# A change to a kernel

A Trainium2 kernel in raw Bass. Each change is traced through the code before it is run; then its result is given, and at the end why.

## The inputs

From the reference program:

~~~python
D_MODEL = 1024
BATCH = 1
SEQ = 512
DEPTH = 1
N_HEADS_A = 8
HEAD_DIM_A = 64
ROT_DIM = HEAD_DIM_A // 4
ROPE_THETA = 500000.0
N_HEADS_IDX = 8
HEAD_DIM_IDX = 64
TOPK_MAX = 256
Q_BLOCK = 128
N_HEADS_R = 4
HEAD_DIM_RK = 128
HEAD_DIM_RV = 256
RET_CHUNK = 128
RET_THETA = 10000.0
D_FF = 2816
NORM_EPS = 1e-6
NEG = -1e30
SPLIT_SIZES = (
    N_HEADS_A * HEAD_DIM_A,
    N_HEADS_A * HEAD_DIM_A,
    N_HEADS_A * HEAD_DIM_A,
    N_HEADS_IDX * HEAD_DIM_IDX,
    HEAD_DIM_IDX,
    N_HEADS_IDX,
    N_HEADS_R * HEAD_DIM_RK,
    N_HEADS_R * HEAD_DIM_RK,
    N_HEADS_R * HEAD_DIM_RV,
    N_HEADS_R * HEAD_DIM_RV,
    D_MODEL,
    D_MODEL,
)
D_IN = sum(SPLIT_SIZES)
D_MIX = D_MODEL
NSA_HEADS = 8
NSA_KV_GROUPS = 2
NSA_HEAD_DIM = 64
NSA_HPG = NSA_HEADS // NSA_KV_GROUPS
CMP_BLOCK = 32
CMP_STRIDE = 16
CMP_HIDDEN = 256
SLC_BLOCK = 64
SLC_TOPK = 8
WINDOW = 512
FORCE_SCORE = 1e4
GLA_HEADS = 4
GLA_DK = 64
GLA_DV = 128
GLA_GATE_RANK = 16
GLA_TAU = 16.0
def setup_inputs(seed=0):
    out = dict(first_inputs(seed))
    for name, value in second_inputs(seed + 1).items():
        if name != "x":
            out[name + "_2"] = value
    return out
def setup_inputs(seed=0):
    import zlib
    import numpy as np
    out = dict(_drawn_inputs(seed))
    spreads = {}
    factors = {'b_ada': 4.107,
     'norm1_w': 7.286,
     'gn_w': 8.0,
     'norm2_w': 7.428,
     'nsa_q_norm_2': 8.0,
     'nsa_k_norm_2': 8.0,
     'cmp_pos_k_2': 8.0,
     'cmp_pos_v_2': 2.724,
     'gla_b_gate_2': 2.895,
     'conv_b_2': 4.06,
     'gla_out_norm_2': 2.957}
    for name, (base, spread) in spreads.items():
        noise = np.random.default_rng([zlib.crc32(name.encode()), seed]).standard_normal(out[name].shape)
        drawn = base * np.exp(spread * noise) if base else spread * noise
        out[name] = __import__('jax').numpy.asarray(drawn.astype(out[name].dtype))
    for name, factor in factors.items():
        out[name] = (out[name] * factor).astype(out[name].dtype)
    return out
~~~

## The kernel

This version passes the check below. Parts that the changes do not touch are left out, as marked.

~~~python
import numpy as np
import concourse.bass as bass
from concourse import mybir
from contextlib import ExitStack
S, D, P, T = 512, 1024, 128, 4
FF = 2816
NEG = -1e30
GONE = -3e38
def const_columns():
    f = np.float32
    p = np.arange(P)
    tri = np.where(p[None, :] <= p[:, None], 0.0, NEG)
# ... lines 13 to 19 left out
    after = (same & (p[:, None] > p[None, :])).astype(f)
# ... lines 21 to 49 left out
def weight_plan():
    plan = []
    def block(key, w, rows, cols, kt=2, first=0, among=None, start=0):
        for j, k in enumerate(range(first, first + rows, kt)):
            plan.append((key, j, w, k, min(kt, first + rows - k), cols))
            if among and j >= start:
                plan.append(among.pop(0))
    def ada(groups, kt):
        return [(f"ada{g}", k, "w_ada", k, kt, [(g * 1024, 1024)]) for g in groups for k in range(0, 8, kt)]
    def w_in(names, among=None):
        at = {"ik": 2048, "iq": 1536, "qa": 0, "ka": 512, "va": 1024, "qr": 2120, "kr": 2632, "vr0": 3144, "vr1": 3656,
              "gr0": 4168, "gr1": 4680, "ga0": 5192, "ga1": 5704, "gb0": 6216, "gb1": 6728}
        for n in names.split():
            block(n, "w_in", 8, [(at[n], 72 if n == "ik" else 512)], 8 if n == "ik" else 2, among=among)
    plan += [("ada01", k, ("w_ada", "w_ada"), 0, 8, [(P * k, P), (D + P * k, P)]) for k in range(8)]
    w_in("ik iq qr kr vr0 vr1 qa ka va gr0 gr1")
    w_in("ga0 ga1 gb0 gb1", ada((2, 3), 1))
    for n in (0, 1):
        block(f"ap{n}", "w_attn_proj", 4, [(512 * n, 512)])
    among = ada((4,), 1)
    for n in (0, 1):
        block(f"rp{n}", "w_ret_proj", 8, [(512 * n, 512)], among=among, start=1 - n)
    for n in (0, 1):
        block(f"wo{n}", "w_out", 8, [(512 * n, 512)], among=among)
    among = ada((5,), 1)
    for j in range(11):
        for c in range(4):
            plan.append((f"up{j}", c, ("w_ffn_gate", "w_ffn_up"), 2 * c, 2, [(256 * j, 256), (256 * j, 256)]))
            if j > 1 and among:
                plan.append(among.pop(0))
# ... lines 80 to 90 left out
    for j in range(11):
        block(f"2up{j}", ("w_up_2", "w_up_2"), 8, [(256 * j, 256), (FF + 256 * j, 256)])
# ... lines 93 to 96 left out
NR, NH, NP = 4, 4, 8
SEVEN = ("dn", "2dn")
GROUPS = [("7", 0), ("7", 1), ("1", 0), ("1", 1), ("7", 2), ("1", 2)] + [(z, u) for z in "25634" for u in range(3)]
# ... lines 100 to 123 stand in the diff
    def mark(self, *events):
        self.n += 1
        for ev in events:
            assert self.known or ev not in self.at, ev
            assert not self.known or self.at[ev] == self.n, ev
            self.at[ev] = self.n
        return self.sem, 1
    def of(self, event):
        return self.sem, (self.at[event] if self.known else 1)
    def now(self):
        return self.sem, self.n
    def settle(self):
        self.n, self.known = 0, True
class On:
    def __init__(self, eng):
        self.eng, self.seen = eng, {}
    def wait_ge(self, sem, value):
        if value > self.seen.get(sem.name, 0):
            self.seen[sem.name] = value
            self.eng.wait_ge(sem, value)
# ... lines 144 to 149 left out
class Weave:
    def __init__(self, ticks, begin):
        self.ticks, self.begin, self.k, self.due, self.sides = ticks, begin, 0, [], []
    def steps(self, name):
        while self.k < len(self.ticks) and self.ticks[self.k][0] == name:
            self.begin(self.k)
            yield self.ticks[self.k][1]
            self.k += 1
            self.run(self.k)
            for entry in list(self.sides):
                if self.k % entry[1] == 0 and next(entry[0], "end") == "end":
                    self.sides.remove(entry)
    def run(self, upto):
        while ready := [x for x in self.due if x[0] <= upto]:
            self.due.remove(ready[0])
            ready[0][1]()
    def after(self, n, f):
        self.due.append((self.k + n, f))
    def beside(self, side, every=1):
        self.sides.append([side, every])
    def settle(self):
        self.run(1 << 30)
    def finish(self):
        self.settle()
        for entry in list(self.sides):
            for _ in entry[0]:
                self.settle()
            self.sides.remove(entry)
        self.settle()
def schedule(chunks):
    place = {(c[0], c[1]): i for i, c in enumerate(chunks)}
    ticks = []
# ... lines 182 to 190 left out
    def up(prefix):
# ... lines 192 to 199 left out
    for key in "qr kr vr0 vr1 qa ka va".split():
# ... lines 201 to 206 left out
    tile("ga0", ["ga0"], 4, 2)
    for key in "ga1 gb0".split():
        tok(key, 4)
    tile("gb1", ["gb1"], 4, 2)
# ... lines 211 to 213 left out
    for key in ("rp1", "wo0", "wo1"):
# ... lines 215 to 227 left out
    sums = {i for i, c in enumerate(chunks) if c[0].startswith("ada")}
    ring = place["2ck", 0]
    plain = [i for i in range(ring) if i not in sums]
    rank = {i: n for n, i in enumerate(plain)}
    avail, at, slot, before = [(v, None) for v in range(NH)], NP, {}, {}
    hi_at, done, load_at = ([[] for _ in range(len(ticks) + 2)] for _ in range(3))
    lows, used, load = [], set(range(NP)), NP + NR
    for k, (name, what, i, last) in enumerate(ticks):
        if k and name == "up" and ticks[k - 1][0] == "wo1":
            avail += [(v, place["wo1", 1]) for v in (NH, NH + 1)]
        if k and name == "2wg" and ticks[k - 1][0] == "2wn":
            avail += [(v, place["2wn1", 1]) for v in (NH, NH + 1)]
        here = max(n for n, p in enumerate(plain) if p <= i)
# ... lines 241 to 243 left out
        while at < ring and at - NR in used:
            if at in sums:
                done[k].append(at)
                used.add(at)
            elif at in rank:
                while avail and avail[0][0] >= NH and not (place["up0", 0] <= at < place["2kv", 0] or at >= place["2up0", 0]):
                    avail.pop(0)
# ... lines 251 to 255 left out
                slot[at], before[at] = avail.pop(0)
                hi_at[k].append(at)
                if at > i:
                    lows.append(at)
                else:
                    done[k].append(at)
                    used.add(at)
            at += 1
        assert i not in rank or i in slot, (name, what)
        if last and i in rank:
            avail.append((slot[i], i))
        while load < ring and load - NR in used:
            load_at[k].append(load)
            load += 1
    assert at == ring
    return place, ticks, hi_at, done, load_at, slot, before
def program(nc, x_in, cst_in, prm_in, bc_in, brow_in, wst, down_in, out):
    f32, f32r = mybir.dt.float32, mybir.dt.float32r
    ALU, ACT, AX = mybir.AluOpType, mybir.ActivationFunctionType, mybir.AxisListType
    MUL, ADD, SUB, MAX, MIN = ALU.mult, ALU.add, ALU.subtract, ALU.max, ALU.min
    CO, NCST = offsets([(k, v.shape[1]) for k, v in const_columns().items()])
# ... lines 277 to 283 stand in the diff
        offs.append(offs[-1] + P * n * (c[2] is not None))
    ctx = ExitStack()
    with ctx:
        def sb(name, shape, dt=f32):
            return ctx.enter_context(nc.sbuf_tensor(name, shape, dt))
        def sem(name):
            return ctx.enter_context(nc.semaphore(name))
# ... lines 291 to 300 left out
        X = sb("X", [P, T, D])
# ... lines 302 to 305 left out
        CST = sb("CST", [P, NCST])
# ... lines 307 to 310 left out
        ST = sb("ST", [P, 640])
# ... lines 312 to 314 left out
        sums_dram = nc.dram_tensor("sums_dram", (len(SEVEN), 4, 11, P, 512), f32, kind="Internal").ap()
        bank = [ctx.enter_context(nc.psum_tensor(f"bank{i}", [P, 512], f32)) for i in range(8)]
        dense, small = Count(sem("s_dense")), Count(sem("s_small"))
        w_hi, act = Count(sem("s_w_hi")), Count(sem("s_act"))
        w_lo, dve = Count(sem("s_w_lo")), Count(sem("s_dve"))
        pool = Count(sem("s_pool"))
        counts = (dense, small, w_hi, act, w_lo, dve, pool)
        s_raw = [sem(f"s_raw{i}") for i in range(NR)]
# ... lines 323 to 329 stand in the diff
        def C(name, a=0, n=None):
            o, w = CO[name]
            return CST[:, o + a:o + (w if n is None else a + n)]
# ... lines 333 to 343 left out
        def stream(i):
# ... lines 345 to 347 left out
            n = SEVEN.index(key[:-1])
            w = down_in[n].rearrange("(k p) n -> p k n", p=P)
            if key[-1] in SUMMED:
                kept = sums_dram[n, SUMMED.index(key[-1])].rearrange("a p c -> p a c")
# ... lines 352 to 354 left out
        def part_of_raw(i):
            to = raw[:, i % NR, 0:widths[i]]
            return to.rearrange("p (k n) -> p k n", k=2) if chunks[i][2] is None and widths[i] == 1024 else to
# ... lines 358 to 362 left out
        def last_sum(g):
            return dve.of(("sum", max(i for i, c in enumerate(chunks) if c[0] == f"ada{g}")))
# ... lines 365 to 415 left out
        LEAST, SUMS = ST[:, 576:592], ST[:, 592:608]
# ... lines 417 to 421 left out
        SGR = [A(11264 + 512 * i, 512) for i in range(4)]
# ... lines 423 to 436 left out
        TN = [A(7264 + 512 * i, 512) for i in range(4)]
# ... lines 438 to 441 left out
        FULL = {n: CST[:, o0 + 1024 * i:o0 + 1024 * i + 1024].rearrange("p (l g n) -> p l g n", l=16, g=2) for i, n in enumerate("kv")}
        SR = [A(9312 + 256 * i, 256).rearrange("p (j v) -> p j v", j=2) for i in range(4)]
        AT = CST[:, o0 + 1024:o0 + 1536]
        TL = A(1632, 512)
# ... lines 446 to 461 left out
        SUMT = CST[:, o0:o0 + 2048]
        SUMMED = "6547"
        BANKS = {z: b for zs, b in (("74", (4, 5)), ("16", (6, 7)), ("2", (0, 1)), ("53", (2, 3))) for z in zs}
        PART = {"1": 0, "5": 0, "7": 1, "6": 1, "2": 2, "3": 2, "4": 3}
        BLOCK = {"dn": "up", "2dn": "2up"}
# ... lines 467 to 476 stand in the diff
            i = LEFT_IN[n]
            if i > 4:
                return [LEFTS[:, o:o + 1024] for o in (2048 * i - 6144, 2048 * i - 5120)]
            return [EF[:, 0:1024] if i == 0 else h[:, 2 * i - 2:2 * i, :].rearrange("p a s -> p (a s)") for EF, h in ((EHF, Hh), (ELF, Hl))]
        def left(z, p, r):
            a = 256 * (p % 4) + 128 * r
            return [x[:, a:a + 128] for x in split_left(GROUPS.index((z, p // 4)))]
        def left_ready(key, n):
# ... lines 485 to 488 left out
            return dve.of((BLOCK[key], "act", 2 * last + 1) if z in "24" else (key, "left sum", z, u))
        def left_free(key, n):
            if LEFT_IN[n] > 4:
                return dve.of((key, "left", 19))
# ... lines 493 to 501 left out
        class Attention:
            def __init__(self, tag, branches, scr, pt, tbank, vbanks, both):
                self.tag, self.scr, self.pt, self.sbanks, self.tbank, self.vbanks, self.both = tag, scr, pt, [4, 5], tbank, vbanks, both
                self.units = [(i, hps, br) for i, sets in enumerate((((0, 1, 2, 3),), ((0, 1), (2, 3)), ((0,), (1,), (2,), (3,)), ((0,), (1,), (2,), (3,))))
                              for hps in sets for br in branches]
                self.first, self.last = branches[0], branches[-1]
                self.base = [sum(2 * len(hps) for _, hps, _ in self.units[:u]) % 16 for u in range(len(self.units))]
# ... lines 509 to 515 left out
        def tensor_program(e, on):
            w = Weave(ticks, lambda k: None)
# ... lines 518 to 532 left out
            def turn(b, srcs, ready, event):
# ... lines 534 to 537 left out
                x.then_inc(*small.mark(event))
# ... lines 539 to 582 left out
            def column_sum(g, b):
# ... lines 584 to 588 left out
                x.then_inc(*small.mark(("summed", g)))
                free[b] = dve.of(("mod", g))
            def row_sum(g, banks):
# ... lines 592 to 596 left out
                x.then_inc(*small.mark(("summed", g)))
# ... lines 598 to 670 left out
            def index():
                for _ in range(12):
                    yield
                for i in (1, 2, 3):
                    n = (i + 1) * P
                    for hps in {1: ((0, 1, 2, 3),), 2: ((0, 1), (2, 3)), 3: ((0,), (1,), (2, 3))}[i]:
                        on.wait_ge(*act.of(("iq", "T", i)))
                        on.wait_ge(*dve.of(("ik", "T")))
                        for b in {index_bank(i, hp, j)[0] for hp in hps for j in (0, 1)}:
                            claim(b)
                        for hp in hps:
                            for j in (0, 1):
                                r = half(j)
                                b, o = index_bank(i, hp, j)
                                x = mm(bank[b][:, o:o + n], iqT[r, hp, tok(i)], ikT[r, 0:n], True, True)
                                x.then_inc(*small.mark(("index", i, 2 * hp + j)))
                                free[b] = act.of(("relu", i, 2 * hp + j))
                        for _ in hps:
                            yield
                            yield
                            if i > 1:
                                yield
# ... lines 693 to 703 left out
            def retention():
                for t in range(T):
                    for hp in (0, 1):
# ... lines 707 to 712 left out
                        x.then_inc(*small.mark(("inner", t, hp)))
# ... lines 714 to 716 left out
                        on.wait_ge(*dve.of(("inner", t, hp)))
# ... lines 718 to 808 left out
            by_tile("ga0", ["ga0"], 8, WIDE, H1, lambda t, n: act.of(("ga0", t)), lambda t: w.finish() if t == 0 else None, 2, True)
# ... lines 810 to 819 left out
            by_tile("gb1", ["gb1"], 8, WIDE, H1, lambda t, n: act.of(("gb1", t)), flip=True)
# ... lines 821 to 827 left out
            by_tile("rp1", ["rp1"], 8, WIDE, HY, lambda t, n: dve.of(("rp1", t)), flip=True)
# ... lines 829 to 833 left out
            by_tile("wo0", ["wo0"], 8, merged, HM, lambda t, n: dve.of(("wo0", t)))
            by_tile("wo1", ["wo1"], 8, merged, HM, lambda t, n: dve.of(("wo1", t)), lambda t: w.after(TURN[t], lambda: norm_turn("n2", t)))
            def up(prefix, tag, freed, fourth=None):
# ... lines 837 to 860 left out
            def seven(key, freed, each=lambda s: None):
                for s, z, g, rows in w.steps(key):
                    i = place[key + z, g]
                    on.wait_ge(*w_lo.of(i))
                    on.wait_ge(*dve.of((key, "left", GROUPS.index((z, g // 2)))))
# ... lines 866 to 1112 left out
        def scalar_program(e, on):
            early = set()
# ... lines 1115 to 1196 left out
            def index():
                for _ in range(12):
                    yield
                for i in (1, 2, 3):
                    n = (i + 1) * P
                    for h in range(8):
                        m = 8 * (i - 1) + h
                        on.wait_ge(*small.of(("index", i, h | 2 if i == 1 else h)))
                        if m >= 2:
                            on.wait_ge(*dve.of(("score", m - 2)))
                        b, o = index_bank(i, h // 2, h % 2)
                        e.activation(RL[m % 2][:, 0:n], bank[b][:, o:o + n], ACT.Relu, scale=0.125).then_inc(*act.mark(("relu", i, h)))
                        yield
                        if i > 1 and h % 2:
                            yield
# ... lines 1212 to 1318 left out
            for t, _, j in w.steps("ga0"):
                if j == 3:
# ... lines 1321 to 1324 left out
                    on.wait_ge(*dense.of(("ga0", t, 0)))
                    e.activation(sga[:, t, :], bank[t % 2][:, :], ACT.Sigmoid).then_inc(*act.mark(("ga0", t)))
# ... lines 1327 to 1335 left out
            for t, n, j in w.steps("gb1"):
                if j == 3:
                    on.wait_ge(*dense.of(("gb1", t, 0)))
                    e.activation(sgb[:, 4 + t, :], bank[t][:, :], ACT.Sigmoid).then_inc(*act.mark(("gb1", t)))
# ... lines 1340 to 1348 left out
            def merged_high(*ks):
                for k in ks:
                    on.wait_ge(*dve.of(("m", k)))
                    on.wait_ge(*(dense.of(("ap1", T - 1)) if k < 4 else dense.of(("rp1", T - 1, 0))))
                    e.activation((Ah if k < 4 else Hh)[:, k, :], sga[:, k, :], ACT.Copy).then_inc(*act.mark(("m", "high", k)))
            for j, t in w.steps("rp0"):
                if j == 3:
                    w.after(2, lambda t=t: merged_high(t))
            for t, n, j in w.steps("rp1"):
# ... lines 1358 to 1360 left out
            for _ in w.steps("wo0"):
# ... lines 1362 to 1369 left out
            def left_high(key, n, freed=None):
# ... lines 1371 to 1373 left out
                e.activation(hi[:, 0:256 * x.shape[1]].rearrange("p (a q) -> p a q", q=256), x, ACT.Copy).then_inc(*act.mark((key, "left", n)))
            for j, a, c in w.steps("up"):
# ... lines 1376 to 1381 left out
                if c == 3 and (j or a):
                    for m in (0, 1):
                        k = 2 * j + m
                        on.wait_ge(*dense.of(("up", j, m)))
                        if k >= 4:
                            on.wait_ge(*dve.of(("up", "act", k - 4)))
                        e.activation(SGR[k % 4], bank[up_bank(j, m)][:, :], ACT.Silu).then_inc(*act.mark(("up", "gate", k)))
            def after_dn(t):
                def root():
# ... lines 1391 to 1393 left out
                    on.wait_ge(*dve.of(("dn", "left", 20)))
# ... lines 1395 to 1398 left out
            def take(z, event, to, ready):
                for r in (0, 1):
                    on.wait_ge(*dense.of(("dn", z, r)))
                    on.wait_ge(*ready(r))
                    e.activation(to[r], bank[BANKS[z][r]][:, :], ACT.Copy).then_inc(*act.mark(("dn", event, r)))
            for s, z, g, rows in w.steps("dn"):
# ... lines 1405 to 1424 left out
            for t, _, j in w.steps("2kv"):
                if j == 3:
                    on.wait_ge(*dense.of(("2kv", t, 0)))
                    on.wait_ge(*dve.of(("dn", "left", 20)))
# ... lines 1429 to 1548 left out
            for j, a, c in w.steps("2up"):
# ... lines 1550 to 1555 left out
                if c == 3 and (j or a):
                    cw = W("cw").rearrange("p (w c) -> p w c", w=3)
                    for m in (0, 1):
                        for half in (0, 1):
                            ch, y = 22 * half + 2 * j + m, (4 * j + 2 * m + half) % 5
                            n = 4 * j + 2 * m + half
                            on.wait_ge(*dense.of(("2up", j, m + 2 * half)))
                            if n >= 5:
                                on.wait_ge(*dve.of(("2up", "act", (n - 5) // 2)))
                            e.activation(CV[y], bank[up_bank(j, m + 2 * half)][:, :], ACT.Identity, scale=cw[:, 2, ch:ch + 1], bias=W("cb", ch, 1)).then_inc(*act.mark(("2up", "tap", ch)))
                        k = 2 * j + m
                        g = (4 * j + 2 * m) % 5
                        on.wait_ge(*dve.of(("2up", "conv", k)))
                        e.activation(CV[g], CV[g], ACT.Silu).then_inc(*act.mark(("2up", "gate", k)))
# ... lines 1570 to 1572 left out
        def vector_program(e, on):
            early = set()
            def consume(i):
                if i in early:
                    return
                early.add(i)
                key, k, n = chunks[i][0], chunks[i][1], width(i)
                if key.startswith("ada"):
                    g = int(key[3:])
                    on.wait_ge(*landed(i))
                    on.wait_ge(*(row_ready[g] if k == 0 else dve.now()))
                    acc = ACC[:, g % 2, :]
                    e.scalar_tensor_tensor(out=acc, in0=raw[:, i % NR, 0:n], scalar=SC[:, k:k + 1], in1=acc, op0=MUL, op1=ADD).then_inc(*dve.mark(("sum", i)))
# ... lines 1586 to 1601 stand in the diff
                    on.wait_ge(*small.of(("summed", g - 2)))
                e.memset(ACC[:, g % 2, :], 0.0).then_inc(*dve.mark(("open", g)))
                row_ready[g] = (s_row[g % 2], 16 * (g // 2))
            def tt(o, a, b, op, *events):
                return e.tensor_tensor(o, a, b, op).then_inc(*dve.mark(*events))
# ... lines 1607 to 1609 left out
            def stt(o, a, s, b, op0, op1, *events):
                return e.scalar_tensor_tensor(out=o, in0=a, scalar=s, in1=b, op0=op0, op1=op1).then_inc(*dve.mark(*events))
# ... lines 1612 to 1617 left out
            def own():
                on.wait_ge(*dve.now())
# ... lines 1620 to 1636 left out
            def norm_low(tag, t):
                full, _ = norm_full(tag, t)
                for n in (0, 1):
                    hi = Hh[:, 4 * n:4 * n + 4, tok(t)]
                    on.wait_ge(*act.of((tag, "high", t, n)))
                    tt(Hl[:, 4 * n:4 * n + 4, tok(t)], full[:, 512 * n:512 * n + 512].rearrange("p (j q) -> p j q", j=4), hi.bitcast(f32), SUB, *[(tag, "low", t)] * n)
# ... lines 1643 to 1678 left out
            def take_columns(g, to, b):
                on.wait_ge(*small.of(("summed", g)))
# ... lines 1681 to 1683 left out
            def take_rows(g, banks, *ready):
                on.wait_ge(*small.of(("summed", g)))
# ... lines 1686 to 1754 left out
            def index():
                for _ in range(12):
                    yield
                for i in (1, 2, 3):
                    n, acc = (i + 1) * P, MASK[i]
                    for h in range(8):
                        m = 8 * (i - 1) + h
                        on.wait_ge(*act.of(("relu", i, h)))
                        wt = IW[:, i, h:h + 1]
                        if h == 0:
                            ts(acc, RL[m % 2][:, 0:n], wt, None, MUL, None, ("score", m))
                        else:
                            own()
                            stt(acc, RL[m % 2][:, 0:n], wt, acc, MUL, ADD, ("score", m))
                        yield
                        if i > 1 and h % 2:
                            yield
                    own()
                    tt(acc[:, i * P:n], acc[:, i * P:n], C("cm", 384, 128), ADD, ("scored", i))
                    scored.add(i)
# ... lines 1775 to 1815 left out
            def retention():
                on.wait_ge(s_bc, 16)
                for t in range(T):
                    for hp in (0, 1):
                        hs, p, pc = (2 * hp, 2 * hp + 1), 2 * t + hp, slice(256 * hp, 256 * hp + 256)
                        on.wait_ge(*small.of(("inner", t, hp)))
# ... lines 1822 to 1864 left out
            def attention(a, mask, mready, coef, cready):
# ... lines 1866 to 1880 left out
                def scale(u):
# ... lines 1882 to 1884 left out
                    sums = SUMS[:, a.base[u]:a.base[u] + 2 * n]
# ... lines 1886 to 1935 left out
            for t, _, j in w.steps("ga0"):
# ... lines 1937 to 1947 left out
            for _ in w.steps("gb1"):
# ... lines 1949 to 1962 left out
            def merge(n, t, group):
                s, a = sgb[:, 4 * n + t, :], sga[:, 4 * n + t, :]
                on.wait_ge(*dense.of(group))
# ... lines 1966 to 1969 left out
            def merged_low(*ks):
                for k in ks:
                    h, l = (Ah, Al) if k < 4 else (Hh, Hl)
                    on.wait_ge(*act.of(("m", "high", k)))
                    tt(l[:, k, :], sga[:, k, :], h[:, k, :].bitcast(f32), SUB, ("m", "low", k))
            for j, t in w.steps("rp0"):
                if j == 3:
                    merge(0, t, ("rp0", t))
                    w.after(3, lambda t=t: merged_low(t))
            for t, n, j in w.steps("rp1"):
                if j == 3:
                    merge(1, t, ("rp1", t, 0))
# ... lines 1982 to 1984 left out
            def gains2():
                take_columns(4, MC[:, 24:32], 7)
                own()
                stt(MC[:, 24:32], MC[:, 24:32], 1.0, W("n2"), ADD, MUL, ("n2 gains",))
            w.after(4, gains2)
            def residual(tmp, group, n, t, b, read, event, again=None):
                on.wait_ge(*dense.of(group))
# ... lines 1992 to 1995 left out
                xs = X[:, t, 512 * n:512 * n + 512]
                tt(xs, xs, tmp, ADD, event)
# ... lines 1998 to 2005 left out
            def left_difference(key, p):
                own()
                row = ACTV[:, 2 * p, :]
                tt(row[:, 256:512], row[:, 0:256], row[:, 256:512], SUB, (key, "difference", p))
# ... lines 2010 to 2017 stand in the diff
                hi, lo = (part[:, 0:256 * x.shape[1]].rearrange("p (a q) -> p a q", q=256) for part in split_left(n))
                tt(lo, x, hi.bitcast(f32), SUB, (key, "left", n))
            def left_work(key, s):
# ... lines 2021 to 2024 left out
            for j, a, c in w.steps("up"):
# ... lines 2026 to 2033 left out
                if c == 3 and (j or a):
                    for m in (0, 1):
                        k = 2 * j + m
                        on.wait_ge(*act.of(("up", "gate", k)))
                        on.wait_ge(*dense.of(("up", j, m + 2)))
                        tt(ACTV[:, k, :], SGR[k % 4], bank[up_bank(j, m + 2)][:, :], MUL, ("up", "act", k))
                        if m == 0:
                            left_difference("dn", j)
            def after_dn(t):
                def last_norm():
# ... lines 2044 to 2046 left out
                    stt(X[:, t, :], X[:, t, :], ss, BC[:, :], MUL, MUL, ("last", "x", t))
# ... lines 2048 to 2051 left out
            def gated(to, n, t, *events):
                own()
                tt(to, to, G[:, 512 * n:512 * n + 512], MUL)
                own()
                xs = X[:, t, 512 * n:512 * n + 512]
# ... lines 2057 to 2063 stand in the diff
                    if s == 20:
                        on.wait_ge(*act.of(("dn", "p1", r)))
                        added(SGR[r], SGR[r], "2", r, "c11 2")
                        gated(SGR[r], 0, r, ("dn", "c11", r))
                    if s == 26:
                        on.wait_ge(*act.of(("dn", "p7", r)))
# ... lines 2070 to 2076 stand in the diff
                        added(A(13312, 512), SGR[r], "3", r, "c12 3")
                        gated(A(13312, 512), 1, r, ("dn", "x", r))
                        after_dn(r)
                    if s == (42, 47)[r]:
                        added(SGR[r], SGR[r], "4", r, "c21 4")
                        gated(SGR[r], 0, 2 + r, ("dn", "x", 2 + r))
                        after_dn(2 + r)
            def keys(name):
# ... lines 2085 to 2087 left out
                def root():
                    on.wait_ge(*act.of((name, "square")))
                    fold(ss, sq.rearrange("p (n d) -> p n d", d=64), ADD, (name, "sum"))
# ... lines 2091 to 2116 left out
            def full(t, i):
# ... lines 2118 to 2120 left out
                for par in (0, 1):
                    r = slice(64 * par, 64 * par + 64)
                    for half in (0, 1):
                        n0, n1 = max(8 * t - half, 0), min(8 * t + 8 - half, 31)
# ... lines 2125 to 2130 stand in the diff
            for t, _, j in w.steps("2kv"):
                if j == 3:
                    w.after(4 + t, lambda t=t: full(t, 0))
# ... lines 2134 to 2140 left out
            def compressed():
# ... lines 2142 to 2159 left out
                stt(sq, n3, 1.0 / 64, n3, MUL, MUL)
# ... lines 2161 to 2252 left out
            for t, _, j in w.steps("2nq"):
                if j == 3:
                    t3, ss = TN[t].rearrange("p (h d) -> p h d", h=8), ST[:, 592 + 8 * t:600 + 8 * t]
# ... lines 2256 to 2283 left out
            def linear():
# ... lines 2285 to 2288 left out
                for v in range(T + 1):
# ... lines 2290 to 2308 left out
                    t3 = TL.rearrange("p (h v) -> p h v", h=4)
# ... lines 2310 to 2341 left out
            for t, n, j in w.steps("2wn"):
                if j == 1:
                    xs = X[:, t, 512 * n:512 * n + 512]
                    on.wait_ge(*dense.of(("2wn", t, n)))
                    tt(xs, xs, bank[(2 * t + n) % 4][:, :], ADD, ("2wn", t, n))
            w.finish()
            for t, n, j in w.steps("2wg"):
                if j == 1:
                    xs = X[:, t, 512 * n:512 * n + 512]
                    on.wait_ge(*dense.of(("2wg", t, n)))
                    own()
                    tt(xs, xs, bank[(2 * t + n) % 4][:, :], ADD, ("2wg", t, n))
# ... lines 2354 to 2358 left out
            for j, a, c in w.steps("2up"):
# ... lines 2360 to 2365 left out
                if c == 3 and (j or a):
                    for m in (0, 1):
                        k, ys = 2 * j + m, []
                        for half in (0, 1):
                            ch, y, b = 22 * half + k, CV[(4 * j + 2 * m + half) % 5], bank[up_bank(j, m + 2 * half)]
                            ys.append(y)
                            on.wait_ge(*act.of(("2up", "tap", ch)))
                            stt(y[:, 1:512], b[:, 0:511], cw[:, 1, ch:ch + 1], y[:, 1:512], MUL, ADD)
                            own()
                            stt(y[:, 2:512], b[:, 0:510], cw[:, 0, ch:ch + 1], y[:, 2:512], MUL, ADD, ("2up", "conv", ch))
                        on.wait_ge(*act.of(("2up", "gate", k)))
                        own()
                        tt(ACTV[:, k, :], ys[0], ys[1], MUL, ("2up", "act", k))
                        if m == 0:
                            left_difference("2dn", j)
            def add_product(z, event, r, h, n):
# ... lines 2382 to 2388 stand in the diff
                left_work("2dn", s)
                if s in ADDED_AT:
                    z, event, h, n = ADDED_AT[s]
                    for r in (0, 1):
                        add_product(z, event, r, h, n)
                if s == 44:
# ... lines 2395 to 2400 stand in the diff
                on.wait_ge(*pool.now())
                e.tensor_tensor(ss, ss, C("mh")[0:ss.shape[0], 0:ss.shape[1]], ALU.pow).then_inc(*pool.mark(event))
            for t in range(T):
                root(ST[:, 16 + t:17 + t], act.of(("n1", "mean", t)), ("n1", "root", t))
            for t in range(T):
                for hp in (0, 1):
                    on.wait_ge(*dve.of(("stats", t, hp)))
                    if t:
                        on.wait_ge(*act.of(("yr", hp, t - 1)))
                    s, q = 12 + 4 * hp, 20 + 2 * hp
# ... lines 2411 to 2418 stand in the diff
                        root(ST[:, 20 + u:21 + u], act.of(("last", "mean", u)), ("last", "root", u))
                root(ST[:, 16 + t:17 + t], act.of(("n3", "mean", t)), ("n3", "root", t))
            for name in ("ks", "kw"):
                root(ST[:, 48:56], dve.of((name, "sum")), (name, "root"))
            for t in range(T):
                if t == 2:
                    root(ST[0:64, 60:61], dve.of(("csum",)), ("croot",))
                root(ST[:, 592 + 8 * t:600 + 8 * t], dve.of(("nq", "sum", t)), ("nq", "root", t))
# ... lines 2427 to 2430 left out
        def sync_program(e, on):
            def load(i):
                prev = i - NR
                if prev >= NP:
                    key, p = chunks[prev][0], chunks[prev][1]
                    if key.startswith("ada"):
                        on.wait_ge(*dve.of(("sum", prev)))
                    else:
                        on.wait_ge(*w_lo.of(prev))
                key, p = chunks[i][0], chunks[i][1]
# ... lines 2441 to 2457 stand in the diff
            def compression(c):
                for m, n in enumerate("kv"):
                    i = place["2c" + n, c]
# ... lines 2461 to 2463 left out
            early = CO["dmask"][0]
# ... lines 2465 to 2469 left out
            e.dma_start(CST[:, 0:early], cst_in[:, 0:early]).then_inc(s_cst, 16)
# ... lines 2471 to 2473 left out
            load(place["iq", 0])
            land(1)
            load(place["ik", 0])
            land(2)
            load(place["iq", 1])
# ... lines 2479 to 2481 left out
            for k in range(4):
                on.wait_ge(*small.of(("mod rows", k)))
                land(k + 4)
                if k == 0:
                    load(place["iq", 2])
            on.wait_ge(s_prm, 16)
            e.dma_start(PRMT[:, now:NPRM], prm_in[:, now:NPRM]).then_inc(s_prm, 16)
            e.dma_start(CST[:, early:NCST], cst_in[:, early:NCST]).then_inc(s_cst2, 16)
            e.dma_start(BC[:, :], bc_in[0]).then_inc(s_bc, 16)
            for name in dict.fromkeys(tk[0] for tk in ticks):
                for what in w.steps(name):
                    if name == "ga0" and what == (0, 0, 3):
                        on.wait_ge(*small.of(("a1", "value", len(att1.units) - 1)))
                        e.dma_start(BC[:, :], bc_in[1]).then_inc(s_bc, 16)
                    if name == "rp1" and what[2] == 3:
# ... lines 2497 to 2503 left out
                    if (name, what) == ("2kw", (1, 1)):
                        on.wait_ge(*dve.of(("ks", "sum")))
# ... lines 2506 to 2515 left out
                    if name == "2dn" and what[0] in FINISHED:
                        event, rows, h, n = FINISHED[what[0]]
                        for r in rows:
                            on.wait_ge(*dve.of(("2dn", event, r)))
                            e.dma_start(out[tok(2 * h + r), 512 * n:512 * n + 512], X[:, 2 * h + r, 512 * n:512 * n + 512]).then_inc(s_out, 16)
            on.wait_ge(s_out, 16 * 2 * T)
        engines = (tensor_program, scalar_program, vector_program, pool_program, sync_program)
# ... lines 2523 to 2561 left out
    for _, _, w, k, kt, cr in weight_plan():
# ... lines 2563 to 2585 left out
~~~

## The check

Each version is built for the chip and then run in the instruction-level simulator with its race detector on. The run must end, and the outputs must be finite and agree with the reference within bounds. A version can fail by a data race, a semaphore race, a deadlock, NaN or inf, wrong values, a read of memory that it has not written, or a refusal by the build. The simulator fills memory that was never written with NaN and refuses most reads of bytes that still belong to an earlier tile.

## Change 1, to the kernel above

~~~diff
--- before.py
+++ after.py
@@ -100,24 +100,9 @@
 def seven_order():
     steps = [(z, g, (0, 1)) for z, u in GROUPS if z != "4" for g in (2 * u, 2 * u + 1)] + [("4", g, (r,)) for r in (0, 1) for g in range(6)]
     return [(s, *step) for s, step in enumerate(steps)]
-EARLY = ("ga0", "ga1", "gb0", "gb1", "ap0", "ap1", "rp0", "rp1", "wo0")
+PAIRS = [(0, 1), (2, 3), (4, 5), (6, 7), (8, 9), (10,)]
 def seven_parts(key):
     return [(key + z, g, None, 0, 1 if g == 5 else 2, [(0, 512)]) for _, z, g, rows in seven_order() if 0 in rows]
-def summing(ticks):
-    load, add, store = ([[] for _ in range(len(ticks) + 2)] for _ in range(3))
-    todo = [(key, p) for key in SEVEN for p in range(11)]
-    early = [k for k, t in enumerate(ticks) if t[0] in EARLY]
-    late = [k for k, t in enumerate(ticks) if t[0] == "up" and t[1][0] > 0]
-    for among, every, after in ((early, 12, 6), (late, 10 / 3, 2)):
-        for n in range(int((len(among) - after - 2) / every) + 1):
-            k = int(n * every)
-            if todo:
-                pair = todo.pop(0)
-                load[among[k]].append(pair)
-                add[among[k + after]].append(pair)
-                store[among[k + after]].append(pair)
-    assert not todo
-    return load, add, store
 class Count:
     def __init__(self, sem):
         self.sem, self.n, self.at, self.known = sem, 0, {}, False
@@ -277,7 +262,6 @@
     PO, NPRM = offsets(PRM)
     chunks = weight_plan()
     place, ticks, hi_at, done_at, load_at, slot, before = schedule(chunks)
-    pair_load_at, pair_sum_at, pair_store_at = summing(ticks)
     widths = [c[4] * sum(n for _, n in c[5]) for c in chunks]
     offs = [0]
     for c, n in zip(chunks, widths):
@@ -323,7 +307,7 @@
         s_row = [sem(f"s_row{i}") for i in range(2)]
         s_pre = [sem(f"s_pre{i}") for i in range(4)]
         s_cst, s_cst2, s_prm, s_bc, s_out = (sem(n) for n in ("s_cst", "s_cst2", "s_prm", "s_bc", "s_out"))
-        s_pair, s_sums = sem("s_pair"), sem("s_sums")
+        s_halves, s_added, s_sums = sem("s_halves"), sem("s_added"), sem("s_sums")
         s_in = [sem(f"s_in{t}") for t in range(T)]
         s_cw = [sem(f"s_cw{i}") for i in range(3)]
         s_x = [sem(f"s_x{t}") for t in range(T)]
@@ -467,10 +451,10 @@
         SPLIT_AT = {**{2 * n - 7: n for n in range(4, 15)}, 25: 15, 27: 16, 29: 17, 31: 19, 32: 18, 33: 20}
         LEFT_IN = [*range(5)] * 3 + [1, 2, 3, 5, 0, 6]
         SUMS_AT = {2: ("6", 0), 4: ("6", 1), 6: ("6", 2), 8: ("5", 0), 9: ("5", 1), 10: ("5", 2), 12: ("3", 0), 14: ("3", 1), 16: ("3", 2)}
+        def summed(key, u):
+            return 6 * SEVEN.index(key) + u
         def stored(key, p):
-            return s_sums, 16 * (11 * SEVEN.index(key) + p + 1)
-        def pair_in(key, p):
-            return s_pair, 16 * (11 * SEVEN.index(key) + p + 1)
+            return s_sums, 64 * (summed(key, min(p // 2, 5)) + 1)
         def group(z, u):
             return A(4096 * u, 4096 if u < 2 else 3072).rearrange("p (a s) -> p a s", s=1024)[:, :, 256 * PART[z]:256 * PART[z] + 256]
         def split_left(n):
@@ -1586,16 +1570,7 @@
                     return
                 on.wait_ge(*w_hi.of(i))
                 e.tensor_tensor(LO[slot[i]][:, 0:n], raw[:, i % NR, 0:n], HI[slot[i]][:, 0:n].bitcast(f32), SUB).then_inc(*w_lo.mark(i))
-            def right_sums(key, p):
-                b11, b12, b21, b22 = (SUMT[:, 512 * q:512 * q + 512] for q in range(4))
-                on.wait_ge(*pair_in(key, p))
-                tt(b22, b22, b12, SUB)
-                own()
-                tt(b12, b12, b11, SUB)
-                tt(b11, b11, b22, ADD)
-                own()
-                tt(b21, b21, b11, SUB, ("right sums", key, p))
-            w = Weave(ticks, lambda k: [[consume(i) for i in done_at[k]], [right_sums(*pair) for pair in pair_sum_at[k]]])
+            w = Weave(ticks, lambda k: [consume(i) for i in done_at[k]])
             row_ready = {}
             def open_sum(g):
                 if g >= 4:
@@ -2010,8 +1985,10 @@
             def left_sum(key, z, u):
                 on.wait_ge(*dve.of((key, "left", GROUPS.index({"6": ("7", u), "5": ("1", u), "3": ("2", u)}[z]))))
                 own()
-                a, b = {"6": (group("4", u), group("7", u)), "5": (group("1", u), group("6", u)), "3": (group("2", u), group("6", u))}[z]
-                tt(group(z, u), a, b, ADD if z == "5" else SUB, (key, "left sum", z, u))
+                if z == "6":
+                    stt(group(z, u), group("7", u), -1.0, group("4", u), MUL, SUB, (key, "left sum", z, u))
+                else:
+                    tt(group(z, u), group({"5": "1", "3": "2"}[z], u), group("6", u), ADD, (key, "left sum", z, u))
             def left_low(key, n):
                 on.wait_ge(*act.of((key, "left", n)))
                 x = group(*GROUPS[n])
@@ -2057,7 +2034,11 @@
                 tt(xs, xs, to, ADD, *events)
             def added(to, a, z, r, event):
                 on.wait_ge(*dense.of(("dn", z, r)))
-                tt(to, a, bank[BANKS[z][r]][:, :], ADD, ("dn", event, r))
+                b = bank[BANKS[z][r]][:, :]
+                if z in "53":
+                    tt(to, b, a, SUB, ("dn", event, r))
+                else:
+                    tt(to, a, b, ADD, ("dn", event, r))
             for s, z, g, rows in w.steps("dn"):
                 left_work("dn", s)
                 for r in (0, 1):
@@ -2070,7 +2051,7 @@
                         added(SGR[2 + r], SGR[2 + r], "5", r, "v")
                     if s == 34 - r:
                         on.wait_ge(*act.of(("dn", "u", r)))
-                        tt(SGR[2 + r], SGR[2 + r], SGR[r], ADD)
+                        tt(SGR[2 + r], SGR[2 + r], SGR[r], SUB)
                         gated(SGR[2 + r], 1, 2 + r)
                     if s == 35:
                         own()
@@ -2125,6 +2106,7 @@
                         a0 = n0 + half - 8 * t
                         pv = W("pe" + n, 8 * half, 8)[r, :].unsqueeze(2).unsqueeze(3).broadcast_to([64, 8, 2, n1 - n0])
                         tt(FULL[n][r, 8 * half:8 * half + 8, :, n0:n1], src[r, :, :, a0:a0 + n1 - n0, par], pv, ADD, *[("full", t, i)] * (par and half))
+            on.wait_ge(*stored("2dn", 10))
             for n in "kv":
                 for g in (0, 1):
                     e.memset(FULL[n][:, :, g, 31:32], 0.0).then_inc(*dve.mark(*[("pads",)] * ((n, g) == ("v", 1))))
@@ -2382,7 +2364,7 @@
                 on.wait_ge(*dense.of(("2dn", z, r)))
                 own()
                 xs = X[:, 2 * h + r, 512 * n:512 * n + 512]
-                tt(xs, xs, bank[BANKS[z][r]][:, :], ADD, ("2dn", event, r))
+                tt(xs, xs, bank[BANKS[z][r]][:, :], SUB if z in "76" and n == 1 else ADD, ("2dn", event, r))
             ADDED_AT = {14: ("7", "c22 7", 1, 1), 16: ("1", "c11 1", 0, 0), 20: ("2", "c11", 0, 0), 26: ("5", "c22 5", 1, 1),
                         32: ("6", "c12 6", 0, 1), 33: ("6", "c21 6", 1, 0), 34: ("6", "c22", 1, 1), 38: ("3", "c12", 0, 1)}
             for s, z, g, rows in w.steps("2dn"):
@@ -2395,6 +2377,33 @@
                     add_product("4", "c21", 0, 1, 0)
             add_product("4", "c21", 1, 1, 0)
         def pool_program(e, on):
+            def right_sums(key, u):
+                ps, g = PAIRS[u], summed(key, u)
+                n, m = len(ps), SEVEN.index(key)
+                t1, t3 = (SUMT[:, o:o + 512 * n].rearrange("p (k c) -> p k c", k=n) for o in (0, 1024))
+                quarters = down_in[m].rearrange("(a q p) (h c) -> q h p a c", q=2, p=P, h=2)[:, :, :, ps[0]:ps[-1] + 1, :]
+                def store(z, t):
+                    e.dma_start(sums_dram[m, SUMMED.index(z), ps[0]:ps[-1] + 1].rearrange("a p c -> p a c"), t).then_inc(s_sums, 16)
+                if g == 0:
+                    on.wait_ge(*dve.of(("inner", T - 1, 1)))
+                else:
+                    on.wait_ge(s_sums, 64 * g)
+                e.dma_start(t3, quarters[1, 1]).then_inc(s_halves, 16)
+                e.dma_start(t1, quarters[0, 1]).then_inc(s_halves, 16)
+                on.wait_ge(s_halves, 32 * (g + 1))
+                e.dma_start(t3, quarters[0, 1], accum_op=ADD).then_inc(s_added, 16)
+                e.dma_start(t1, quarters[0, 0], accum_op=ADD).then_inc(s_added, 16)
+                on.wait_ge(s_added, 64 * g + 32)
+                store("7", t3)
+                store("5", t1)
+                on.wait_ge(s_sums, 64 * g + 32)
+                e.dma_start(t1, quarters[1, 1], accum_op=ADD).then_inc(s_added, 16)
+                on.wait_ge(s_added, 64 * g + 48)
+                store("6", t1)
+                on.wait_ge(s_sums, 64 * g + 48)
+                e.dma_start(t1, quarters[1, 0], accum_op=ADD).then_inc(s_added, 16)
+                on.wait_ge(s_added, 64 * g + 64)
+                store("4", t1)
             def root(ss, ready, event):
                 on.wait_ge(*ready)
                 e.tensor_scalar(ss, ss, 1e-6, None, ADD).then_inc(*pool.mark())
@@ -2411,8 +2420,14 @@
                     e.tensor_scalar(STAT[:, q:q + 2], STAT[:, s:s + 4].rearrange("p (h c) -> p h c", c=2)[:, :, 1], 1e-6, None, ADD).then_inc(*pool.mark())
                     on.wait_ge(*pool.now())
                     e.tensor_tensor(STAT[:, q:q + 2], STAT[:, q:q + 2], C("mh", 0, 2), ALU.pow).then_inc(*pool.mark(("dev", t, hp)))
+            for u in range(6):
+                right_sums("dn", u)
+            for u in (0, 1):
+                right_sums("2dn", u)
             for t in range(T):
                 root(ST[:, 16 + t:17 + t], act.of(("n2", "mean", t)), ("n2", "root", t))
+            for u in (2, 3, 4, 5):
+                right_sums("2dn", u)
             for t in range(T):
                 if t != 1:
                     for u in (0, 1) if t == 0 else (t,):
@@ -2441,17 +2456,8 @@
                 if key[:-1] in SEVEN and key[-1] in SUMMED:
                     on.wait_ge(*stored(key[:-1], min(2 * p + 1, 10)))
                 e.dma_start(part_of_raw(i), stream(i)).then_inc(s_raw[i % NR], 16)
-            def pair_load(key, p):
-                if (key, p) == (SEVEN[0], 0):
-                    on.wait_ge(*dve.of(("inner", T - 1, 1)))
-                else:
-                    on.wait_ge(s_sums, stored(key, p)[1] - 16)
-                e.dma_start(SUMT.rearrange("p (k n) -> p k n", k=2), down_in[SEVEN.index(key)].rearrange("(k p) n -> p k n", p=P)[:, 2 * p:2 * p + 2, :]).then_inc(s_pair, 16)
-            def pair_store(key, p):
-                on.wait_ge(*dve.of(("right sums", key, p)))
-                e.dma_start(sums_dram[SEVEN.index(key), :, p].rearrange("q p c -> p q c"), SUMT.rearrange("p (q c) -> p q c", q=4)).then_inc(s_sums, 16)
             FINISHED = {24: ("c11", (0, 1), 0, 0), 38: ("c22", (0, 1), 1, 1), 41: ("c12", (0, 1), 0, 1), 46: ("c21", (0,), 1, 0), 47: ("c21", (1,), 1, 0)}
-            w = Weave(ticks, lambda k: [[load(i) for i in load_at[k]], [pair_store(*pair) for pair in pair_store_at[k]], [pair_load(*pair) for pair in pair_load_at[k]]])
+            w = Weave(ticks, lambda k: [load(i) for i in load_at[k]])
             def row(g):
                 on.wait_ge(*dve.of(("open", g)))
                 e.dma_start(ACC[0:1, g % 2, :], brow_in[g:g + 1, :]).then_inc(s_row[g % 2], 16)
~~~

### Trace

1. Hunks, in order.
- `summing` and `EARLY` go, with their call. `PAIRS` lists six groups of row pairs.
- `s_pair` is replaced by `s_halves` and `s_added`.
- `stored` becomes `64 * (6 * key + min(p // 2, 5) + 1)` on `s_sums`.
- The vector `right_sums` goes, with its `pair_in` wait and two `own()`.
- `left_sum`, `added`, step `34 - r` and `add_product` change signs.
- A vector wait `stored("2dn", 10)` precedes the `FULL` memsets.
- A pool `right_sums` issues plain and accumulating DMAs into `SUMT` and stores to `sums_dram`. It runs 8 times before the `n2` roots and 4 times after.
- Sync loses `pair_load` and `pair_store`.

2. Right operands. `(a q p) (h c)` splits 2816 rows as 11·2·128, so `quarters[q, h]` is row block 2a+q, column half h. This matches the old `2 * p:2 * p + 2`. With B11=[0,0], B12=[0,1], B21=[1,0], B22=[1,1], the stores are:
- "7" = B22+B12
- "5" = B12+B11
- "6" = B11+B12+B22 = T
- "4" = T+B21

Each goes to `SUMMED.index(z)`, the index `stream` reads. For u=0, `t1` is columns 0..1023 and `t3` is 1024..2047. For u=5, n=1 gives 0..511 and 1024..1535, stored to row `10:11`. All 11 rows of all four slots are written for both keys.

3. Left operands. `left_difference` makes part 1 equal A11−A21 ("7"). Part 0 is A11, part 2 is A12 and part 3 is A22. The new `stt` gives (−1·"7") − "4" = A21−A11−A22 = S. Then "5" = A11+S = A21−A22 and "3" = A12+S. The products are P1=A11·B11, P2=A12·B21, P7=(A11−A21)(B12+B22), P6=S·T, P5=(A21−A22)(B11+B12), P3=(A12+S)·B22 and P4=A22(T+B21).

4. Do the signs recombine?
- P1+P6+P7+P4: the (B12+B22) terms of P6 and P7 cancel, and A22·T cancels, leaving A21·B11+A22·B21 = C21.
- P5+P3−P1−P6: S·B22 cancels, and (A21−A22−S)(B11+B12) = A11(B11+B12). What remains is A11·B12+A12·B22 = C12.
- P5−P1−P6 = A11·B12−S·B22. Subtracting P7 leaves A21·B12+A22·B22 = C22.

`BANKS` pairs "16", "53" and "74". `ADDED_AT` adds P1 only to c11, P5 only to c22 and P7 only to c22. So the passing code is right only if the later product accumulates, giving banks P1+P6, P5+P3 and P7+P4. The matmul flags themselves are left out.

5. `2dn` against step 4. `SUB if z in "76" and n == 1` gives c22 = −P7+P5−(P1+P6) and c12 = −(P1+P6)+(P5+P3). For c21, with n=0, it gives (P1+P6)+(P7+P4). c11 stays P1+P2. All four agree.

6. `dn` against step 4. The `take` calls are left out. The events `p1`, `p7` and `u` name copies of P1, P7 and P1+P6.
- s=26: `tt(to, b, a, SUB)` gives P5−P7.
- s=34−r: subtracting `SGR[r]` gives C22.
- s=35: bank "3" minus `SGR[r]` gives C12, written to `A(13312, 512)`, so `SGR[r]` survives.
- s=42 or 47: bank "4" is added, giving C21.

The swapped `tt` still has a single PSUM input, the most that the Trainium skill, PSUM — Partial Sum Buffer, allows a vector instruction.

7. Pool semaphores. The Trainium skill, DMA: Bandwidth & Descriptors, warns that DMAs in flight on one semaphore can fill each other's count, and that one queue does not order them. Can a wait here be met early?
- g=0: two loads, wait `s_halves` 32. Two accumulates, wait `s_added` 32. Two stores, wait `s_sums` 32. Then `s_added` 48, `s_sums` 48, `s_added` 64, and the last store takes `s_sums` to 64.
- g=1 begins with `on.wait_ge(s_sums, 64 * g)` = 64, then waits `s_halves` 64.
- g=6 ("2dn", 0) waits 384, then `s_halves` 224 and `s_added` 416, 432, 448.
- g=11 waits 704 and ends at 768.

Every wait equals the total of all increments issued so far on that semaphore. Each accumulate follows the wait on the previous writer and on the store reading its tile. The two concurrent accumulates target `t3` and `t1`, which are disjoint. That page permits accumulation only from GpSimd, the engine used here.

8. Outside waits on `s_sums`. `load` uses `min(2 * p + 1, 10)`. For "dn", p=0 gives 64, p=2 gives 192 and p=5 gives 384. For "2dn", p=5 gives 768. Chunk p covers pairs 2p and 2p+1, which is `PAIRS[p]`. Group g+1 issues no store until pool has itself waited for 64(g+1). That value is therefore reached only by group g's last store.

9. Aliases of `SUMT`. `FULL` spans the same `o0:o0 + 2048`, and `AT` lies inside it. Could the memsets or `full` overwrite `t1` while the last store reads it? `on.wait_ge(*stored("2dn", 10))` = 768 is the final total, and it stands before both on the vector engine. The writer of `AT` is left out. For the constants held there earlier, g=0 keeps the old guard `dve.of(("inner", T - 1, 1))`. It now also follows pool's waits on `("stats", 3, hp)`. Which constants sit at `o0` is left out.

10. Is there a cycle? After g=0, `right_sums` waits only on pool's own DMAs. The `inner` mark belongs to vector `retention` and follows `small.of(("inner", t, hp))`. The `n2` roots come after 8 groups and the `last` and `n3` roots after 12, so they are delayed but not blocked. The vector wait for 768 needs the `n2` roots, which need `act` means from before "up". That is earlier than the wait in every program.

11. Removed waits.
- Vector loses `pair_in` and two `own()` at scattered ticks of ga0..wo0 and "up". The printed neighbours carry their own guards. `merged_low` waits on `("m", "high", k)`, `left_difference` opens with `own()`, `gains2` has `own()`, and `left_sum` keeps its `left` wait and `own()` ahead of the new `stt`.
- Sync loses its waits on `inner` and `right sums`. Its `BC` reload keeps `small.of(("a1", "value", ...))`, and `load` keeps its `w_lo` or `sum` wait per raw slot.
- The bodies of `merge` and `residual` are partly left out.

12. Build. No SBUF or PSUM is added, and there is one more semaphore. Each DMA moves at most 128×2 contiguous runs of 512 f32, with partitions on dim 0 on the SBUF side. `CST` and `sums_dram` are f32, and pool touches no PSUM.

13. Weighing. The algebra closes for both keys, every shared-semaphore wait sits at a full total, and no cycle appears in the printed lines. The remaining possibilities, ranked, are a race exposed by a removed incidental wait, then a refusal of the accumulating DMA. Neither shows in the printed code. The riskiest new access is the late pool traffic on `SUMT` against `FULL`, closed by `on.wait_ge(*stored("2dn", 10))`. The version is expected to pass.

Verdict before the run: it passes the check (chance of passing: 72 in 100).

### Result

The version passed the check. It also gave the right result on a Trainium2 chip.

## Why change 1 passed

A near version failed with a data race:

~~~text
RaceCondition: Single-core race (core 0)
WRITE(CST) without proper synchronization with prior op READ(CST) that updates s_sums to 768, but this WRITE only waited on s_sums >= 752. The prior op is SDMA packets on SWDGE queue 0 (qPoolDynamic) engines 0,1,2,3,4,5,6,7,8,9,10,11,12,13,14,15 (#119 on engine 0).
Prior Instruction I-3072 :  PL DMACopy wait:S[s_added]>=768 out=[dt.float32@sums_dram_set+4980736:[[512, 128], [1, 512]]] in=[dt.float32@CST_set+272:[[3510, 128], [1, 512]]] queue=qPoolDynamic mode=Copy oob_is_err=True cce_op=AluOpType.bypass single_packet=False ant_dge_precooked=False  update:S[s_sums]+=16
[cut]
~~~

From that version to this one:

~~~diff
--- before.py
+++ after.py
@@ -2107,4 +2107,5 @@
                         pv = W("pe" + n, 8 * half, 8)[r, :].unsqueeze(2).unsqueeze(3).broadcast_to([64, 8, 2, n1 - n0])
                         tt(FULL[n][r, 8 * half:8 * half + 8, :, n0:n1], src[r, :, :, a0:a0 + n1 - n0, par], pv, ADD, *[("full", t, i)] * (par and half))
+            on.wait_ge(*stored("2dn", 10))
             for n in "kv":
                 for g in (0, 1):
~~~

The easiest place to break is the shared scratch. `SUMT = CST[:, o0:o0 + 2048]` covers the same columns as `FULL`. The change moves the `SUMT` traffic to the pool queue, and four of its twelve groups come after the `n2` roots, so they run late. The rule comes from the Trainium skill, DMA: Bandwidth & Descriptors: only a DMA's full completion increment says that it has finished. Twelve groups of four stores at 16 each bring `s_sums` to 768. `stored("2dn", 10)` is 64·(6+5+1) = 768. `on.wait_ge(*stored("2dn", 10))` puts that wait on the vector engine ahead of the `FULL` memsets and `full`.

The near version lacks that line. Its message names I-3072, a pool DMA that waits on `s_added>=768`, reads 512 columns of `CST` and takes `s_sums` to 768. This is `store("4", t1)` of group g=11, where n=1. The racing write to `CST` was ordered only behind 752 = 64·11+48, one store short. The printed message does not name the writer; it is likely a `FULL` memset or a `tt` in `full`, since the added wait precedes both.

Inside `right_sums` every wait on `s_halves`, `s_added` and `s_sums` equals the running total of its semaphore, and the new signs recombine into the four quarters. The chip run gave the right result too.

The trace in hindsight. Step 9 decided it: it asked whether the memsets or `full` could overwrite `t1` under the last store and closed with the wait at 768, the race that the near version shows. Steps 4 to 7 closed the algebra and the semaphore totals. Steps 4 and 6 rested on left-out matmul flags and `take` calls, step 9 on the left-out writer of `AT` and the constants at `o0`, step 11 on the partly printed `merge` and `residual`. The result settles the two doubts of step 13: the build accepted the accumulating DMA, and the detector reported no race from the removed waits.

To carry over. When DMA work on a scratch region moves to another queue or to a later point, list every alias of that region and check that the next writer is ordered after the last DMA that reads it, here by a wait for the full semaphore total, not a total one store short.
